# A change to a kernel

A Trainium2 kernel in Tile. Each change is traced through the code before it is run; then its result is given, and at the end why.

## The inputs

From the reference program:

~~~python
D_MODEL = 1024
BATCH = 1
SEQ = 1024
DEPTH = 1
N_META = 16
SSM_WIDTH = D_MODEL // 2
SSM_GROUP = 16
SSM_GROUPS = SSM_WIDTH // SSM_GROUP
SSM_STATE = 64
MLSTM_WIDTH = D_MODEL // 2
MLSTM_HEADS = 4
MLSTM_HEAD_DIM = MLSTM_WIDTH // MLSTM_HEADS
MLSTM_CHUNK = 64
QK_CONV = 4
FFN_DIM = 2816
FFN_CONV = 3
NORM_EPS = 1e-6
PAD_LOG_INPUT_GATE = -1e4
IN_WIDTHS = (SSM_WIDTH, MLSTM_WIDTH, MLSTM_WIDTH, MLSTM_WIDTH, MLSTM_WIDTH, MLSTM_HEADS, MLSTM_HEADS, D_MODEL, D_MODEL)
IN_SPLITS = tuple(int(s) for s in np.cumsum(IN_WIDTHS)[:-1])
N_IN = int(sum(IN_WIDTHS))
HEAD_DIM = 64
D_MIX = D_MODEL
RWKV_WIDTH = D_MIX // 2
ATTN_WIDTH = D_MIX - RWKV_WIDTH
RWKV_HEADS = RWKV_WIDTH // HEAD_DIM
ATTN_HEADS = ATTN_WIDTH // HEAD_DIM
W_LORA = max(32, int(round(1.8 * RWKV_WIDTH ** 0.5 / 32)) * 32)
A_LORA = max(32, int(round(1.8 * RWKV_WIDTH ** 0.5 / 32)) * 32)
G_LORA = max(32, int(round(0.6 * RWKV_WIDTH ** 0.8 / 32)) * 32)
ATTN_COLS = 3 * ATTN_WIDTH
def setup_inputs(seed=0):
    out = dict(first_inputs(seed))
    for name, value in second_inputs(seed + 1).items():
        if name != "x":
            out[name + "_2"] = value
    return out
def setup_inputs(seed=0):
    import zlib
    import numpy as np
    out = dict(_drawn_inputs(seed))
    spreads = {}
    factors = {}
    for name, (base, spread) in spreads.items():
        noise = np.random.default_rng([zlib.crc32(name.encode()), seed]).standard_normal(out[name].shape)
        drawn = base * np.exp(spread * noise) if base else spread * noise
        out[name] = jnp.asarray(drawn.astype(out[name].dtype))
    for name, factor in factors.items():
        out[name] = (out[name] * factor).astype(out[name].dtype)
    return out
~~~

## The kernel

This version passes the check below. Parts that the changes do not touch are left out, as marked.

~~~python
import math
from contextlib import ExitStack, contextmanager
import concourse.bass as bass
import concourse.tile as tile
from concourse import mybir
from concourse._compat import with_exitstack
F32 = mybir.dt.float32
F32R = mybir.dt.float32r
I32 = mybir.dt.int32
AF = mybir.ActivationFunctionType
ALU = mybir.AluOpType
AX = mybir.AxisListType
PSUM = bass.MemoryType.PSUM
DRAM = bass.MemoryType.DRAM
P = 128
D = 1024
KD = 8
NM = 16
T1 = 1040
T2 = 1024
NCK = 130
FF = 2816
NF = 22
EPS = 1e-6
MAGIC = 12582912.0
TWO_PI = 6.283185307179586
P1 = 6.28125
P2 = TWO_PI - P1
NEG = -1.0e30
NT = 256
# ... lines 31 to 37 stand in the diff
HF = 514
CHF = [(12, 268), (268, 526), (526, 782), (782, 1040)]
CH2 = [(0, 512), (512, 1024)]
TOK = [(0, 16)] + [(16 + 128 * i, 144 + 128 * i) for i in range(8)]
FFN_TAGS = dict(XE=3, WC=1, WU=2, RW=2, SH=6, SL=6, SS=2)
class Build:
    def __init__(self, ctx, tc, I, out, dbg=None):
        self.tc, self.nc, self.I, self.out, self.dbg = tc, tc.nc, I, out, dbg or {}
        self.const = ctx.enter_context(tc.tile_pool(name="const", bufs=1))
        self.glob = ctx.enter_context(tc.tile_pool(name="glob", bufs=1))
        self.tags = {"XHa": (self.glob, 4), "XHb": (self.glob, 4), "XLa": (self.glob, 4), "XLb": (self.glob, 4), "R": (self.glob, 1), "T": (self.glob, 3)}
        self.wp = ctx.enter_context(tc.tile_pool(name="wp", bufs=2))
        for t in ("wraw", "whi", "wlo"):
            self.tags[t] = (self.wp, 2)
        self.dr = ctx.enter_context(tc.tile_pool(name="dr", bufs=1, space=DRAM))
        self.n, self.sm, self.nsq, self.rdg = 0, None, 2, "T"
        self.turn = {"XH": 1, "XL": 1}
    def nm(self, s):
        self.n += 1
        return f"{s}_{self.n}"
    @contextmanager
    def region(self, name, **tags):
        pool = lambda n, b: self.tc.tile_pool(name=n, bufs=b, reuse_waits="tile")
        with pool(name, 1) as p, pool(name + "s", 2) as q, pool(name + "c", 1) as c:
# ... lines 62 to 64 left out
            yield
            self.tags, self.sm, self.const = old
    @contextmanager
    def then(self, outer, first, tags, second):
        with self.region(outer, Y=8), ExitStack() as a, ExitStack() as b:
# ... lines 70 to 74 left out
            yield leave
    def psum(self, ctx):
        self.pp = ctx.enter_context(self.tc.tile_pool(name="ps", bufs=1, space=PSUM))
        self.use, self.nq, self.nmm = {}, 0, 0
        self.big = [f"m{i}" for i in range(NMM)]
    def bank(self, shape, use):
        if use == "m":
            self.nmm += 1
            use = self.big[self.nmm % len(self.big)]
        return self.pp.tile(shape, F32, tag=self.use.get(use, use), name=self.nm("p" + use), bufs=1)
    def slot(self, shape, dtype=F32, name="s", tag="S"):
        if tag in self.turn:
            self.turn[tag] ^= 1
            tag += "ab"[self.turn[tag]]
        pool, n = self.tags[tag]
        return pool.tile(shape, dtype, tag=tag, name=self.nm(name), bufs=n)
    def pack(self, sizes, name="pk", tag="S"):
        t = self.slot([P, SLOT], name=name, tag=tag)
        res, o = [], 0
        for n in sizes:
            res.append(t[:, o:o + n])
# ... lines 96 to 101 left out
    def small(self, shape, dtype=F32, tag="t", bufs=None):
        return self.sm.tile(shape, dtype, tag=tag, name=self.nm(tag), bufs=bufs)
    def mm_ps(self, shape):
        return self.bank(shape, "m")
    def q_ps(self, shape):
        self.nq += 1
        if self.use:
            return self.bank(shape, f"q{self.nq % 2}")
        return self.bank(shape, f"x{self.nq % (8 - NMM)}")
# ... lines 111 to 117 left out
    def dma(self, out, in_):
        self.nc.sync.dma_start(out=out, in_=in_)
    def store(self, out, in_):
        self.nc.scalar.dma_start(out=out, in_=in_)
    def tt(self, o, a, b, op, eng=None):
        (eng or self.nc.vector).tensor_tensor(out=o, in0=a, in1=b, op=op)
    def ts(self, o, a, s1, op0, s2=None, op1=None, eng=None):
        kw = {} if op1 is None else {"op1": op1}
        (eng or self.nc.vector).tensor_scalar(out=o, in0=a, scalar1=s1, scalar2=s2, op0=op0, **kw)
    def stt(self, o, a, s, b, op0, op1):
        self.nc.vector.scalar_tensor_tensor(out=o, in0=a, scalar=s, in1=b, op0=op0, op1=op1)
    def act(self, o, a, f, **kw):
        self.nc.scalar.activation(o, a, f, **kw)
    def split(self, src, shape, name="hl", hi_eng="act", tag=("XH", "XL")):
        hi = self.slot(shape, F32R, name + "h", tag[0])
        lo = self.slot(shape, F32R, name + "l", tag[1])
        self.split_to(hi, lo, src, hi_eng)
        return hi, lo
    def split_to(self, hi, lo, src, hi_eng="act", lo_eng=None):
        if hi_eng == "act":
            self.nc.scalar.copy(hi, src)
        else:
            self.ts(hi, src, 1.0, ALU.mult, eng=self.nc.gpsimd)
        self.tt(lo, src, hi.bitcast(F32), ALU.subtract, eng=lo_eng)
    def weights(self, segs, gain=None):
        kt = max(k + s.shape[0] // P for s, k, _ in segs)
        m = max(c + s.shape[1] for s, _, c in segs)
        raw = self.wp.tile([P, kt, m], F32, tag="wraw", name=self.nm("wraw"))
# ... lines 146 to 153 left out
    def wcol(self, src, c0, m, gain=None):
# ... lines 155 to 157 left out
        nc.tensor.matmul(ps, a[0], b[0], start=start, stop=False, **kw)
        nc.tensor.matmul(ps, a[0], b[1], start=False, stop=False, **kw)
        nc.tensor.matmul(ps, a[1], b[0], start=False, stop=stop, **kw)
    def proj(self, w, rhs, chunks, sink, m0=0, m=P):
# ... lines 162 to 202 left out
    def params(self, specs):
        nc = self.nc
        res, group, rows = {}, [], 0
        def flush():
            nonlocal group, rows
            if not group:
                return
            st = self.wp.tile([P, P], F32, tag="wraw", name=self.nm("pst"))
            if rows < P:
                nc.gpsimd.memset(st, 0.0)
            r = 0
            for _, src, n in group:
                self.dma(out=st[r:r + n, :], in_=src)
                r += n
            ps = self.q_ps([P, P])
            nc.tensor.transpose(ps, st, self.ident)
            t = self.cst([P, rows], name="par")
            nc.vector.tensor_copy(t, ps[:, :rows])
            r = 0
            for name, _, n in group:
                res[name] = t[:, r:r + n]
                r += n
            group, rows = [], 0
# ... lines 226 to 244 left out
    def rstd(self, ps, w, n, out=None):
        nc = self.nc
        nb, bw = self.blocks(w)
# ... lines 248 to 259 left out
    def square_acc(self, acc, src, j, a, b, scale=1.0):
        if j == 0:
            self.act(acc[:, a:b], src, AF.Square, scale=scale)
        else:
            sq = self.small([P, 512], tag="sq", bufs=self.nsq)[:, :b - a]
            self.act(sq, src, AF.Square, scale=scale)
            self.tt(acc[:, a:b], acc[:, a:b], sq, ALU.add, eng=self.nc.gpsimd)
    def square_sum(self, ps, src, start, stop, scale=1.0):
        n = src.shape[1]
        sq = self.small([P, 264], tag="sqs", bufs=3)[:, :n] if n <= 264 else self.small([P, 512], tag="sq", bufs=self.nsq)[:, :n]
        self.act(sq, src, AF.Square, scale=scale)
        self.add_sums(ps, sq, start, stop)
    def rstd_chunk(self, out, acc, a, b, n):
        ps = self.sums_ps()
        self.add_sums(ps, acc[:, a:b], True, True)
        self.rstd(ps, b - a, n, out[:, a:b])
    def load_x(self):
# ... lines 277 to 286 left out
        for g in range(3):
            toks = TOK[3 * g:3 * g + 3]
            g0, g1 = toks[0][0], toks[-1][1]
            for k in range(KD):
# ... lines 291 to 299 left out
                else:
                    sq = self.small([P, 512], tag="sq", bufs=self.nsq)[:, :g1 - g0]
# ... lines 302 to 339 left out
        self.tt(a, ib, rhi.unsqueeze(2).to_broadcast(sh), ALU.mult, eng=g)
        self.tt(b, ib, rlo.unsqueeze(2).to_broadcast(sh), ALU.mult, eng=g)
        self.tt(t, a, b, ALU.add, eng=g)
# ... lines 343 to 346 left out
        self.tt(a, a, b, ALU.add, eng=g)
        self.ts(a, a, 3.1415925, ALU.min, -3.1415925, ALU.max, eng=g)
        self.act(sin, a, AF.Sin, scale=sgn[:, 0:1])
        self.stt(a, a, -1.0, a, ALU.mult, ALU.max)
        self.act(cos, a, AF.Sin, scale=-1.0, bias=self.hpi[:, 0:1])
    def ssm_params(self):
        nc, I, g = self.nc, self.I, self.nc.gpsimd
# ... lines 354 to 358 left out
        st = self.slot([32, 2, 2, 64], name="lst", tag="T")
# ... lines 360 to 362 left out
        ps = self.q_ps([P, 2, G])
# ... lines 364 to 369 left out
        self.dma(out=dt, in_=I["ssm_log_dt"].to_broadcast([P, G]))
# ... lines 371 to 377 left out
        ais, ain, _ = (v9(t) for t in pk[1])
# ... lines 379 to 425 left out
        self.tt(self.bb, b1, zrb, ALU.mult, eng=g)
        self.tt(bt, b2, zib, ALU.mult, eng=g)
        self.tt(self.bb, self.bb, bt, ALU.add, eng=g)
        self.tt(self.bb2, b2, zrb, ALU.mult, eng=g)
        self.tt(bt, b1, zib, ALU.mult, eng=g)
        self.tt(self.bb2, self.bb2, bt, ALU.subtract, eng=g)
# ... lines 432 to 436 left out
        self.c1, self.c2 = (g16(t) for t in self.pack([512, 512], "c12", "Y"))
# ... lines 438 to 455 left out
    def ssm_tables(self, j):
        nc, g = self.nc, self.nc.gpsimd
        gs = slice(8 * j, 8 * j + 8)
# ... lines 459 to 478 left out
        ks = t.rearrange("p a b c -> p a (b c)")[:16]
# ... lines 480 to 508 left out
        self.dma(out=du, in_=us)
# ... lines 510 to 528 left out
        self.tt(sw, sw, sin, ALU.mult, eng=g)
        self.tt(z, z, sw, ALU.add, eng=g)
# ... lines 531 to 536 left out
        self.tt(sw, sw, sin, ALU.mult, eng=g)
# ... lines 538 to 548 left out
        self.dma(out=dy, in_=sw)
# ... lines 550 to 566 left out
        self.dma(out=dst[:, F0:], in_=t[:, F0:])
# ... lines 568 to 577 left out
    def rsqrt_small(self, y, x, t):
        self.ts(y.bitcast(I32), x.bitcast(I32), -0.5, ALU.mult, 1597463007.0, ALU.add)
        for _ in range(3):
            self.tt(t, y, y, ALU.mult)
            self.stt(t, t, -0.5, x, ALU.mult, ALU.mult)
            self.stt(y, t, 1.5, y, ALU.add, ALU.mult)
# ... lines 584 to 587 left out
        ps = self.q_ps([P, 9, 2])
# ... lines 589 to 619 left out
    def gate_math(self):
# ... lines 621 to 627 left out
        self.dma(out=bg, in_=self.I["b_gates"].to_broadcast([P, 8]))
# ... lines 629 to 646 left out
        ps = self.q_ps([P, 2, n])
# ... lines 648 to 652 left out
        pt = self.q_ps([n, P])
# ... lines 654 to 670 left out
        pb = self.q_ps([P, 2, n])
# ... lines 672 to 681 left out
        self.dma(out=dm.rearrange("n h t -> (n h) t"), in_=mr)
# ... lines 683 to 688 left out
        self.act(floor, floor, AF.Exp, scale=-1.0)
# ... lines 690 to 706 left out
        self.act(th, c, AF.Tanh, scale=0.5 / s)
        self.stt(c, th, 1.0, c, ALU.add, ALU.mult)
        self.dma(out=dst, in_=c)
    def mlstm_head(self, h):
        nc, g = self.nc, self.g
        qT, kT = (self.slot([P, T1], name="qk", tag="U") for _ in range(2))
        self.dma(out=qT, in_=self.dq[0, h])
        self.dma(out=kT, in_=self.dq[1, h])
        mb = self.slot([P, T1], name="mb", tag="T")
        self.dma(out=mb[:, :16], in_=g["dm"][0:1, h, 0:16].to_broadcast([P, 16]))
        self.dma(out=mb[:, 16:].rearrange("p (n t) -> p n t", t=P),
                 in_=g["dm"][1:, h, :].unsqueeze(0).to_broadcast([P, 8, P]))
        pT = self.slot([P, T1], name="pT")
# ... lines 720 to 726 left out
        self.tt(qs, qs, qT, ALU.mult, eng=nc.gpsimd)
# ... lines 728 to 745 left out
        ss, r, f, t0 = (self.small([P, 9], tag=t) for t in ("ss", "rr", "ff", "t0"))
# ... lines 747 to 749 left out
        for i, (a, b) in enumerate(TOK):
# ... lines 751 to 756 left out
            sq = self.small([P, 512], tag="sq", bufs=self.nsq)
# ... lines 758 to 779 left out
        to = self.slot([P, T1], name="to", tag="T")
        self.dma(out=to[:, F0:], in_=self.dq[2, h][:, F0:])
# ... lines 782 to 834 left out
    def rows(self, weights, rhs, ch, acc, sink, scale, apart, between={}):
# ... lines 836 to 859 left out
    def mix_out(self, mg, leave):
# ... lines 861 to 878 left out
        def update(a, b, rp, xrs, tag):
            tot = self.sums_ps()
            for j0, xr in zip((0, 4), xrs):
                sq = self.slot([P, 4, 258], name="sq4", tag=tag)[:, :, :b - a]
# ... lines 883 to 893 left out
        def step(i):
            update(*CHF[i], rp[i], residual(*CHF[i], "U", "U"), "T")
            fx.early(CHF[i][0] - F0, CHF[i][1] - F0)
        late = []
# ... lines 898 to 909 left out
    def unit(self, fx, src, c0, dst, fine=False):
        nc, n, pool = self.nc, fx.n, self.nc.gpsimd
        r1 = self.wp.tile([P, 4, 2 * P], F32, tag="wraw", name=self.nm("wra"))
# ... lines 913 to 922 left out
        def piece(a, eng=None):
# ... lines 924 to 927 left out
        self.tt(s1, a21, a22, ALU.add, eng=pool)
        self.tt(s2, s1, a11, ALU.subtract, eng=pool)
        w["s2"] = piece(s2)
        w["s1"] = piece(s1)
        self.tt(a21, a11, a21, ALU.subtract, eng=pool)
        w["s3"] = piece(a21)
        self.tt(a12, a12, s2, ALU.subtract, eng=pool)
        w["s4"] = piece(a12)
        w["a22"] = piece(a22, pool)
        ch = [(0, 256), (256, n)] if fine or n > 512 else [(0, n)]
        acc = {}
        def prod(bank, wn, xn, start=False, stop=True):
# ... lines 940 to 971 left out
        self.nb = 0
# ... lines 973 to 994 left out
    def down(self, hid, w_down, y, last, each=None, after=None, between=None):
        nc = self.nc
        def load(f):
            g = self.slot([P, T2], name="hid", tag="T")
            self.dma(out=g, in_=hid[f])
            gh, gl, wh, wl = (self.slot(s, F32R, "dn", t) for s in ([P, T2], [P, KD, P]) for t in ("XH", "XL"))
            nc.scalar.copy(gh, g)
            self.tt(gl, g, gh.bitcast(F32), ALU.subtract, eng=nc.gpsimd)
            raw = self.wp.tile([P, KD, P], F32, tag="wraw", name=self.nm("wd")) if f % 2 else self.slot([P, KD, P], name="wd", tag="RW")
            self.dma(out=raw, in_=w_down[f * P:f * P + P, :].rearrange("f (k m) -> f k m", m=P))
            self.split_to(wh, wl, raw)
            return (gh, gl), (wh, wl)
# ... lines 1007 to 1025 left out
        nc, I, par = self.nc, self.I, self.par
# ... lines 1027 to 1030 left out
        self.dx2 = self.dram([KD, P, T2], "dx2")
# ... lines 1032 to 1077 left out
        self.dma(out=self.mixl, in_=self.I["rwkv_shift_mix_2"][:, 1664:1696].rearrange("o p -> p o"))
# ... lines 1079 to 1092 left out
    def lora_weights(self):
# ... lines 1094 to 1097 left out
        for i, nme in enumerate(("w_lora_up_2", "a_lora_up_2")):
            raw = self.slot([96, 512], name="lr", tag="V")
# ... lines 1100 to 1104 left out
    def out_gate(self):
        nc = self.nc
        self.dbon = self.dram([4, P, 2, T2], "dbon")
        raw = self.slot([96, 512], name="lr", tag="V")
        self.dma(out=raw, in_=self.I["g_lora_up_2"][0])
        lg = self.slot([96, 2, 512], F32R, "lg", "J")
        self.split_to(lg[:, 0], lg[:, 1], raw)
        for a, b in CH2:
            raw = self.slot([96, 512], name="gr", tag="V")
# ... lines 1114 to 1138 left out
        self.dma(out=self.dlora[:P], in_=l1)
        l2 = self.shifted(1664, 32, self.mixl[:, 0:1])
        self.act(l2, l2, AF.Tanh, scale=0.5)
        self.dma(out=self.dlora[P:], in_=l2)
    def lora_part(self, part):
        nc = self.nc
        raw = self.slot([64, NT], name="lrw", tag="V")
        self.dma(out=raw, in_=self.dlora[:64, NT * part:NT * part + NT])
# ... lines 1147 to 1175 left out
    def removal(self, j, k):
        nc = self.nc
        kk, sq, rn = (self.slot([P, T2], name="rm", tag="A") for _ in range(3))
# ... lines 1179 to 1185 left out
        self.act(sq, sq, AF.Exp, scale=-0.5)
        self.stt(rn, rn, -0.5, sq, ALU.mult, ALU.mult)
        self.tt(rn, rn, sq, ALU.mult, eng=nc.gpsimd)
        self.stt(rn, rn, 1.5, sq, ALU.add, ALU.mult)
        self.tt(kk, kk, rn, ALU.mult)
        self.dma(out=self.drkv[3, j], in_=kk)
    def rwkv_unit(self, u, sl):
# ... lines 1193 to 1195 left out
        ch = lambda t: t.rearrange("p q (c t) -> p q c t", t=32)
        V, tw, cs, sq, rn, ta, kk = (self.slot([P, 2, NT], name="pr", tag="V") for _ in range(7))
# ... lines 1198 to 1214 left out
        self.act(tw, cs, AF.Exp, scale=rate)
        self.act(cs, cs, AF.Exp, scale=-rate)
# ... lines 1217 to 1224 left out
        ps = self.q_ps([P, 2, NT])
        nc.tensor.matmul(ps, self.blk, rn, start=True, stop=True)
        self.tt(sq, ps, V, ALU.mult)
        self.dma(out=self.dbon[2 * g:2 * g + 2, :, 0, t0:t0 + NT].rearrange("q p t -> p q t"), in_=sq)
# ... lines 1229 to 1235 left out
        for e in range(2):
            r = slice(64 * e, 64 * e + 64)
            ps = self.q_ps([P, 4, 3, 32])
            for k in range(2):
                for q in range(2):
                    for c in range(4):
                        o = ps[32 * c:32 * c + 32, 2 * k + q]
                        t = slice(128 * k + 32 * c, 128 * k + 32 * c + 32)
                        at = dict(start=True, stop=True, tile_position=(64 * e, 32 * c))
# ... lines 1245 to 1252 left out
        for X, o in ((kk, LR.rearrange("p k h i c -> p (k h) i c")[:, :, 0, :64]), (ta, LR.rearrange("p k h i c -> p (k h) i c")[:, :, 1, :64]), (K, KT)):
# ... lines 1254 to 1275 left out
    def rwkv_maps(self, unit):
# ... lines 1277 to 1280 left out
        for k in range(2):
# ... lines 1282 to 1284 left out
            nc.scalar.copy(LR[:, k, :, 0], ps)
        maps = []
        for k in range(2):
            A = self.slot([96, 4, 4, 96], name="A", tag="A")
            by = lambda t: t.rearrange("p c (q e) t -> p e q c t", e=2)
            nc.scalar.copy(A.rearrange("p c h t -> p (c h) t")[:64, :, :64], self.ident[:64, :64].unsqueeze(1).to_broadcast([64, 16, 64]))
            for c in range(4):
                self.dma(out=A[64:, c, :, :64], in_=KT[32 * c:32 * c + 32, 4 * k:4 * k + 4])
            for e in range(2):
                r = slice(64 * e, 64 * e + 64)
                ps = self.map_ps([P, 2, 4, 32])
                for q in range(2):
                    nc.scalar.copy(by(A)[:64, e, q, :, 64:], R[r, q, 128 * k:128 * k + 128].rearrange("p (c t) -> p c t", t=32))
                    for c in range(4):
                        t = slice(128 * k + 32 * c, 128 * k + 32 * c + 32)
# ... lines 1300 to 1302 left out
            for c in range(4):
                r = slice(32 * c, 32 * c + 32)
# ... lines 1305 to 1308 left out
            yield A, wd
    def map_ps(self, shape):
        self.nmp += 1
        return self.bank(shape, ("c1", "m2")[self.nmp % 2])
    def rwkv_state(self, g, c):
        st = self.rstate.setdefault(g, {})
        if c not in st and c < T2 // 32:
            st[c] = self.small([96, 4, 64], tag=f"ST{g}", bufs=3)
            self.dma(out=st[c][64:96], in_=self.dvn[32 * c:32 * c + 32, 2 * g:2 * g + 2, :].rearrange(
                "t q (e v) -> t (q e) v", e=2))
            if c == 0:
                self.nc.gpsimd.memset(st[c][:64], 0.0)
        return st.get(c)
    def rwkv_chain(self, u, k, A, wd):
        nc = self.nc
        part, g = u // 2, u % 2
        yv = self.small([P, 2, P], tag="yv", bufs=2)
        with self.tc.high_priority():
            for c in range(4):
# ... lines 1328 to 1332 left out
                nxt = self.rwkv_state(g, cg + 1)
# ... lines 1334 to 1336 left out
                if nxt is not None:
                    self.tt(nxt[:64].rearrange("p (q e) v -> p q e v", q=2), ps[:64].rearrange("p (q e) v -> p q e v", q=2),
                            wd[:, :, cc].unsqueeze(3).to_broadcast([64, 2, 2, 64]), ALU.mult)
                nc.scalar.copy(yv[32 * c:32 * c + 32], ps[64:].rearrange("p (q e) v -> p q (e v)", q=2))
                self.rstate[g].pop(cg)
        t0 = NT * part + 128 * k
        self.dma(out=self.dyn[t0:t0 + P, 2 * g:2 * g + 2, :], in_=yv)
# ... lines 1344 to 1346 left out
    def rwkv(self):
        self.xt = self.small([P, 8, P], tag="xt", bufs=1)
        self.nc.gpsimd.memset(self.xt, 0.0)
        self.cp = self.bank([96, 2, 4, 64], "c0")
        prev, chains = None, []
        for u in range(NU + 1):
# ... lines 1353 to 1359 left out
            if prev:
                for k, m in enumerate(self.rwkv_maps(prev)):
                    chains.append((u - 1, k) + m)
                    if len(chains) > 2:
                        self.rwkv_chain(*chains.pop(0))
# ... lines 1365 to 1367 left out
    def rwkv_out(self, g, part):
        nc, par, pool = self.nc, self.par, self.nc.gpsimd
        t0 = NT * part
        nb = NT // P
        n = 4 * nb
        yn = self.slot([P, nb, 2, P], name="yn", tag="V")
        self.dma(out=yn, in_=self.dyn[t0:t0 + NT, 2 * g:2 * g + 2, :].rearrange("(t p) q v -> p t q v", p=P))
        y = yn.rearrange("p t q (e v) -> p (t q e) v", v=64)
        s, m, r, t = (self.small([P, n], tag=f"gn{i}", bufs=1) for i in range(4))
        nc.vector.tensor_reduce(out=s, in_=y, axis=AX.X, op=ALU.add)
        self.ts(m, s, 1.0 / 64.0, ALU.mult)
        self.tt(y, y, m.unsqueeze(2).to_broadcast([P, n, 64]), ALU.subtract)
        sq = self.slot([P, n, 64], name="sq", tag="V")
        self.act(sq, y, AF.Square)
        nc.vector.tensor_reduce(out=s, in_=sq, axis=AX.X, op=ALU.add)
        self.ts(m, s, 1.0 / 64.0, ALU.mult, 64e-5, ALU.add)
        self.rsqrt_small(r, m, t)
        self.tt(y, y, r.unsqueeze(2).to_broadcast([P, n, 64]), ALU.mult, eng=pool)
        for q in range(2):
            j = 2 * g + q
# ... lines 1388 to 1394 stand in the diff
            self.stt(b, ps.rearrange("p i t -> p (i t)"), par["ln_x_w"][:, j:j + 1], b, ALU.mult, ALU.add)
            self.stt(b, b, par["ln_x_b"][:, j:j + 1], bon[:, 1], ALU.add, ALU.mult)
            h, l = self.yr[j]
# ... lines 1398 to 1416 stand in the diff
            for j in range(4):
                w = self.wcol(self.I["w_in_2"][0], 1696 + 512 * i + j * P, P)
                t = self.slot([P, T2], name="at", tag="T")
                self.proj(w, self.x, CH2, lambda ci, a, b, ps: self.tt(t[:, a:b], ps, self.rs[:, a:b], ALU.mult))
                self.dma(out=self.dqkv[i, j], in_=t)
            if i < 2:
                self.rotary(i)
    def rotary_tables(self):
        nc, pool = self.nc, self.nc.gpsimd
        ii = self.small([P, 4], I32, tag="ii", bufs=1)
        ff = self.small([P, 5], tag="ff", bufs=1)
        pool.iota(ii[:, 0:1], pattern=[[0, 1]], base=0, channel_multiplier=1)
        for i, m in enumerate((7, 8, 112)):
# ... lines 1430 to 1435 left out
        fh = self.small([P, 1], F32R, tag="fh", bufs=1)
        nc.vector.tensor_copy(fh, ff[:, 3:4])
        self.tt(ff[:, 4:5], ff[:, 3:4], fh.bitcast(F32), ALU.subtract)
        w = self.slot([P, 5, P], name="rw", tag="A")
        it = w[:, 0].bitcast(I32)
# ... lines 1441 to 1444 left out
        t = self.small([P, 2, P], tag="rot", bufs=1)
# ... lines 1446 to 1448 left out
    def rotary(self, i):
        rows = self.dqkv[i].rearrange("j (h d) (b t) -> b d (j h) t", h=2, t=P)
        a, b = (self.slot([P, 8, P], name="ro", tag="T") for _ in range(2))
# ... lines 1452 to 1456 left out
        self.tt(b, b, self.sin.to_broadcast([P, 8, P]), ALU.mult, eng=self.nc.gpsimd)
# ... lines 1458 to 1460 left out
    def attn_mask(self):
        self.maskT = self.distance_mask([[1, T2]], 0, -1)
        self.mask = self.slot([P, T2], name="mask", tag="L")
        for h in range(2):
            ps = self.q_ps([P, 4, P])
            for i in range(4):
                d = 7 - 4 * h - i
                self.nc.tensor.transpose(ps[:, i], self.maskT[:, d * P:d * P + P], self.ident)
            self.nc.scalar.copy(self.mask[:, 512 * h:512 * h + 512], ps.rearrange("p i t -> p (i t)"))
    def distance_mask(self, pattern, base, cm):
# ... lines 1471 to 1473 left out
        di, bi = new("di", I32, "J"), new("bi", I32, "T")
# ... lines 1475 to 1491 left out
        return m
    def attn_tiles(self):
        pool = self.nc.gpsimd
        self.kl, self.qm = ([self.slot([P, T2], F32R, n, t) for t in ("XHa", "XHa", "A")] for n in ("kl", "qm"))
        self.vx = [self.slot([P, 8, 2, 65], name="vx", tag="XLa") for _ in range(2)]
        for kl in self.kl:
            self.ts(kl[64:66], self.ones[64:66, 0:1].to_broadcast([2, T2]), 1.0, ALU.mult, eng=pool)
# ... lines 1499 to 1521 stand in the diff
            nch = 1 if w <= 512 else 2
            for n in range(nch):
                a, b = n * (w // nch), (n + 1) * (w // nch)
                bb = max(b, 256)
                ps = self.mm_ps([P, bb - a])
# ... lines 1527 to 1625 stand in the diff
        for j in range(4):
            raw = self.slot([P, T2], name="yr", tag="YR")
            self.dma(out=raw, in_=self.dy[j])
            ys.append(self.split(raw, [P, T2], "ys", tag=("V", "XL")))
        acc = self.slot([P, T2], name="acc", tag="R")
        self.dx3 = self.dram([KD, P, T2], "dx3")
        x = []
        for j in range(KD):
            x.append(self.slot([P, T2], name="xr", tag="Y"))
            self.dma(out=x[j], in_=self.dx2[j])
        weights = lambda j: self.wcol(self.I["w_out_2"][0][4 * P:], j * P, P)
        def sink(j, a, b, ps):
            t = x[j][:, a:b]
            self.tt(t, t, ps, ALU.add)
            self.store(out=self.dx3[j, :, a:b], in_=t)
            return t
        most = lambda ch, *a: self.rows(weights, ys, ch, acc, sink, 1.0, *a)
        fx = Halves(self, x, n, self.par["ffn_norm_gain"])
        ch = [(a, a + 256) for a in range(0, T2, 256)]
        rs = most(ch[:2], False)
        def step(i):
            fx.scale(*ch[i], rs[i])
            fx.early(*ch[i])
        rs += most(ch[2:], True, {1: lambda: step(0), 3: lambda: step(1)})
        leave()
        for i in (2, 3):
            fx.scale(*ch[i], rs[i])
            fx.front(ch[i][0] - n, ch[i][1] - n)
        fx.back()
        return fx
    def ffn2(self, fx):
        nc, I, par = self.nc, self.I, self.par
        w = I["w_ffn_up_2"][0]
        hid = self.hidden(fx, w[:, :FF], w[:, FF:], par["ffn_conv_w"], par["ffn_conv_b"], AF.Silu)
        y = [self.slot([P, T2], name="y", tag="Y") for _ in range(KD)]
        g = self.slot([P, D], name="g", tag="WC")
        self.dma(out=g, in_=I["final_norm_gain_2"].unsqueeze(0).to_broadcast([P, D]))
# ... lines 1663 to 1668 left out
        def after(a, b):
            for i in range(a // P, b // P):
                o = self.slot([P, D], name="o", tag="XE")
                ss, m, r, t = (self.small([P, 2], tag=f"fn{i}", bufs=2) for i in range(4))
                pss = []
                for h in range(2):
                    ps = self.q_ps([P, 4, P])
                    for k in range(4):
                        nc.tensor.transpose(ps[:, k, :], y[4 * h + k][:, i * P:i * P + P], self.ident)
                    pss.append(ps.rearrange("p k d -> p (k d)"))
                    self.act(o[:, 512 * h:512 * h + 512], pss[h], AF.Square, accum_out=ss[:, h:h + 1])
                m, r, t = m[:, :1], r[:, :1], t[:, :1]
                self.tt(m, ss[:, :1], ss[:, 1:], ALU.add)
                self.ts(m, m, 1.0 / D, ALU.mult, EPS, ALU.add)
                self.rsqrt_small(r, m, t)
                for h in range(2):
                    c = slice(512 * h, 512 * h + 512)
# ... lines 1686 to 1688 left out
class Halves:
    def __init__(self, B, x, n, gain):
        self.B, self.x, self.n, self.gain, self.op, self.tmp = B, x, n, gain, {}, None
    def scale(self, a, b, rs):
        for k in range(KD):
            t = self.x[k][:, a:b]
            self.B.stt(t, t, self.gain[:, k:k + 1], rs, ALU.mult, ALU.mult)
    def put(self, name, k, tag, src, a, b, eng=None):
        op = self.op.setdefault(name, [])
        if k == len(op):
            t = self.B.slot([P, 2, self.n], F32R, name, tag)
            op.append((t[:, 0], t[:, 1]))
        self.B.split_to(op[k][0][:, a:b], op[k][1][:, a:b], src, lo_eng=eng)
    def early(self, a, b):
        for i, (name, tag) in enumerate((("x11", "XH"), ("x21", "XL"))):
            for k in range(4):
                self.put(name, k, tag, self.x[2 * k + i][:, a:b], a, b, self.B.nc.gpsimd)
    def front(self, a, b):
        B, n, pool = self.B, self.n, self.B.nc.gpsimd
        if self.tmp is None:
            self.tmp = B.slot([P, 2, 2, 258], name="t12", tag="WC")
            u, v = (B.slot([P, 2, n], name="t34", tag="WU") for _ in range(2))
# ... lines 1711 to 1713 left out
        for k in range(4):
            x11, x12, x21, x22 = (self.x[2 * k + i][:, h * n + a:h * n + b] for i in range(2) for h in range(2))
            t1, t2 = (self.tmp[:, k % 2, i, :b - a] for i in range(2))
            B.tt(t1, x12, x11, ALU.subtract)
            B.tt(t2, x22, t1, ALU.subtract)
            self.put("t2", k, "XH", t2, a, b)
            self.put("t1", k, "XL", t1, a, b)
            B.tt(self.t3[k][:, a:b], x22, x12, ALU.subtract, eng=pool)
            B.tt(self.t4[k][:, a:b], x21, t2, ALU.subtract, eng=pool)
# ... lines 1723 to 1728 left out
def block1(B, leave):
    B.load_x()
    B.x = list(zip(B.xh, B.xl))
# ... lines 1732 to 1743 left out
def block2(B):
    B.rstate = {}
    B.nsq = 2
    B.dy = B.dram([4, P, T2], "dy2")
    with B.region("b2m", A=3, J=2, B=2, K=6, L=3, V=7, U=1):
        B.use = {t: f"x{i}" for i, t in enumerate(("q0", "q1", "a", "c0", "c1"))}
        B.big, B.nmp = ["m0", "m1"], 0
# ... lines 1751 to 1754 left out
        B.attn_mask()
        B.out_gate()
        B.rkv(0)
        B.rwkv()
        B.attn_in()
        B.attn_tiles()
        B.yr = [tuple(B.slot([P, T2], F32R, "yr", t) for t in ("XHb", "XLb")) for _ in range(4)]
        for part in range(T2 // NT):
# ... lines 1763 to 1769 stand in the diff
def emit(tc, I, out, dbg=None):
    with ExitStack() as ctx:
        B = Build(ctx, tc, I, out, dbg)
        B.constants()
        B.psum(ctx)
        B.par = B.params([
            ("g_mix_pre", I["g_mix_pre"][0].rearrange("(k p) -> k p", p=P), 8),
            ("g_mix_post", I["g_mix_post"][0].rearrange("(k p) -> k p", p=P), 8),
# ... lines 1778 to 1800 left out
        with B.then("y1", "b1", dict(S=10, U=2), "f1") as leave:
# ... lines 1802 to 1823 left out
~~~

## The check

Each version is built for the chip and then run in the instruction-level simulator with its race detector on. The run must end, and the outputs must be finite and agree with the reference within bounds. A version can fail by a data race, a semaphore race, a deadlock, NaN or inf, wrong values, a read of memory that it has not written, or a refusal by the build. The simulator fills memory that was never written with NaN and refuses most reads of bytes that still belong to an earlier tile. Tile gives a tile its slot at its first write; tiles of one tag take their slots in the order in which the code first writes them, while other ready work may be reordered; a deadlock over slots is found when the kernel is built. The race detector takes semaphore waits and drains, with what follows from them, as order. Queue order serves between TensorE's matmuls and transposes, except in the row-tile case below; on another engine it does not order a compute instruction's write after an earlier compute instruction's read, whatever the distance. It also counts as data races, when nothing orders them, two engines on one PSUM bank and 32-partition quadrant, reads included; two matmuls from different row tiles of one tiling mode into one bank and quadrant; and two Pool instructions in which different Q7 cores both read or both write the same 16 partitions, the cores being counted from each operand's start partition. A wait on an engine's compute instruction covers its earlier compute instructions. Most reads of SBUF or PSUM bytes last written under another tensor's name are refused, padding included.

## Change 1, to the kernel above

~~~diff
--- before.py
+++ after.py
@@ -31,7 +31,7 @@
 NC = NT // 32
 NU = 2 * T2 // NT
 SLOT = 1056
-FREE = 1
+FILL = 30
 NMM = 3
 CH1 = [(0, 352), (352, 696), (696, 1040)]
 F0 = 12
@@ -1388,7 +1388,7 @@
             bon = self.slot([P, 2, NT], name="bon", tag="V")
             nc.vector.tensor_copy(bon[:, 0, :1], yn[:, 0, q, :1])
             self.dma(out=bon, in_=self.dbon[j, :, :, t0:t0 + NT])
-            ps = self.q_ps([P, nb, P])
+            ps = self.bank([P, nb, P], "q1")
             for i in range(nb):
                 nc.tensor.transpose(ps[:, i, :], yn[:, i, q], self.ident)
             b = bon[:, 0]
@@ -1398,19 +1398,30 @@
             self.split_to(h[:, t0:t0 + NT], l[:, t0:t0 + NT], b, lo_eng=pool)
             self.dump("yr", b, lambda o: o[j][:, t0:t0 + NT])
     def mix_rwkv(self):
-        w = self.I["w_out_2"][0][:4 * P]
+        wo = self.I["w_out_2"][0][:4 * P]
+        def load(j):
+            raw, h, l = (self.slot([P, 4, P], dt, "wo", "V") for dt in (F32, F32R, F32R))
+            self.dma(out=raw, in_=wo[:, j * P:j * P + P].rearrange("(k p) m -> p k m", p=P))
+            return raw, h, l
+        nxt = load(0)
+        yield
+        self.split_to(nxt[1], nxt[2], nxt[0])
+        yield
         for j in range(KD):
-            raw, h, l = (self.slot([P, 4, P], dt, "wo", "V") for dt in (F32, F32R, F32R))
-            self.dma(out=raw, in_=w[:, j * P:j * P + P].rearrange("(k p) m -> p k m", p=P))
-            self.split_to(h, l, raw)
+            (_, h, l), nxt = nxt, load(j + 1) if j + 1 < KD else None
             for a, b in CH2:
                 x = self.slot([P, 512], name="xo", tag="K")
                 self.dma(out=x, in_=self.dx2[j, :, a:b])
                 ps = self.bank([P, 512], "q1")
                 for k, (yh, yl) in enumerate(self.yr):
                     self.mm3(ps, (h[:, k], l[:, k]), (yh[:, a:b], yl[:, a:b]), k == 0, k == 3)
-                self.tt(x, x, ps, ALU.add)
-                self.store(out=self.dx2[j, :, a:b], in_=x)
+                    def later(x=x, ps=ps, j=j, a=a, b=b):
+                        self.tt(x, x, ps, ALU.add)
+                        self.store(out=self.dx2[j, :, a:b], in_=x)
+                    if k == 1 and a and nxt:
+                        yield lambda w=nxt: self.split_to(w[1], w[2], w[0])
+                    else:
+                        yield later if k == 3 else None
     def attn_in(self):
         self.dqkv = self.dram([3, 4, P, T2], "dqkv")
         for i in range(3):
@@ -1499,23 +1510,28 @@
         for vx in self.vx:
             pool.memset(vx[:, :, :, 64:], 1.0)
         self.dmx = self.dram([8, 2, 8, P], "dmx")
-    def attn_max(self, j, e, hd):
+    def attn_heads(self, h):
         nc, pool = self.nc, self.nc.gpsimd
-        h = 2 * j + e
-        r = slice(64 * e, 64 * e + 64)
+        j, r = h // 2, slice(64 * (h % 2), 64 * (h % 2) + 64)
         kl, qm = self.kl[h % 3], self.qm[h % 3]
         qq, kk = (self.slot([P, T2], F32R, n, t) for n, t in (("qq", "A" if h % 3 > 1 else "whi"), ("kk", "J" if h % 3 > 1 else "wlo")))
-        hd[h] = qq, kk
-        for i, t in ((0, qq), (1, kk)):
-            raw = self.slot([P, T2], name="raw", tag="wraw")
+        self.hd[h] = qq, kk
+        raws = [self.slot([P, T2], name="raw", tag="wraw") for _ in range(2)]
+        for i, raw in enumerate(raws):
             for o in (0, 64):
                 self.dma(out=raw[o:o + 64], in_=self.dqkv[i, j][r])
-            nc.scalar.copy(t, raw)
-            if i == 0:
-                nc.scalar.copy(qm[:64], raw[:64])
-                self.tt(qq[64:], raw[64:], qq[64:].bitcast(F32), ALU.subtract, eng=pool)
-            else:
-                self.tt(kl[:64], raw[:64], kk[:64].bitcast(F32), ALU.subtract, eng=pool)
+        yield
+        nc.scalar.copy(qq, raws[0])
+        self.tt(qq[64:], raws[0][64:], qq[64:].bitcast(F32), ALU.subtract, eng=pool)
+        yield
+        nc.scalar.copy(kk, raws[1])
+        self.tt(kl[:64], raws[1][:64], kk[:64].bitcast(F32), ALU.subtract, eng=pool)
+        yield
+        nc.scalar.copy(qm[:64], raws[0][:64])
+        yield
+    def attn_max(self, h):
+        nc = self.nc
+        kl, qm, (qq, kk) = self.kl[h % 3], self.qm[h % 3], self.hd[h]
         mx = self.small([P, 9], tag="mx", bufs=2)
         for i in range(8):
             w = (i + 1) * P
@@ -1527,99 +1543,161 @@
                 qs = slice(i * P, i * P + P)
                 nc.tensor.matmul(ps, qq[:, qs], kk[:, a:bb], start=True, stop=False)
                 nc.tensor.matmul(ps, qm[:64, qs], kl[:64, a:bb], start=False, stop=True)
-                nc.vector.tensor_tensor_reduce(
+                yield lambda ps=ps, i=i, n=n, nch=nch, a=a, b=b: nc.vector.tensor_tensor_reduce(
                     out=ps[:, :b - a], in0=ps[:, :b - a], in1=self.mask[:, (7 - i) * P + a:(7 - i) * P + b], scale=1.0,
                     scalar=mx[:, 8:9] if n else -3.0e38, op0=ALU.add, op1=ALU.max,
                     accum_out=mx[:, i:i + 1] if n == nch - 1 else mx[:, 8:9])
-                yield
         pt = self.mm_ps([8, P])
         nc.tensor.transpose(pt, mx[:, :8], self.ident)
-        mh = self.small([8, 2, P], F32R, tag="mh", bufs=1)
-        self.act(mh[:, 0], pt, AF.Copy, scale=-1.0)
-        self.stt(mh[:, 1], pt, -1.0, mh[:, 0].bitcast(F32), ALU.mult, ALU.subtract)
-        self.dma(out=self.dmx[h].rearrange("r i t -> i r t"), in_=mh.bitcast(F32))
-        self.dma(out=qm[64:66].bitcast(F32), in_=self.dmx[h].rearrange("r i t -> r (i t)"))
+        def later():
+            mh = self.small([8, 2, P], F32R, tag="mh", bufs=1)
+            self.act(mh[:, 0], pt, AF.Copy, scale=-1.0)
+            self.stt(mh[:, 1], pt, -1.0, mh[:, 0].bitcast(F32), ALU.mult, ALU.subtract)
+            self.dma(out=self.dmx[h].rearrange("r i t -> i r t"), in_=mh.bitcast(F32))
+            self.dma(out=qm[64:66].bitcast(F32), in_=self.dmx[h].rearrange("r i t -> r (i t)"))
+        yield later
     def attn_values(self, j):
-        vT = self.slot([P, T2], name="vT", tag="wraw")
+        vT = self.slot([P, T2], name="vT", tag="U")
         self.dma(out=vT, in_=self.dqkv[2, j])
+        yield
+        yield
         for h in range(2):
             ps = self.bank([P, 4, P], "q0")
             for i in range(4):
                 b = 4 * h + i
                 self.nc.tensor.transpose(ps[:, i, :], vT[:, b * P:b * P + P], self.ident)
-            self.nc.scalar.copy(self.vx[j % 2][:, 4 * h:4 * h + 4, :, :64], ps.rearrange("p i (e v) -> p i e v", e=2))
-    def attn_sum(self, j, e, hd):
+            yield lambda: self.nc.scalar.copy(self.vx[j % 2][:, 4 * h:4 * h + 4, :, :64], ps.rearrange("p i (e v) -> p i e v", e=2))
+    def attn_norm(self, j, on, st):
         nc, pool = self.nc, self.nc.gpsimd
-        kl, qm, vx = self.kl[(2 * j + e) % 3], self.qm[(2 * j + e) % 3], self.vx[j % 2]
-        qq, kk = hd.pop(2 * j + e)
-        if e == 0:
-            self.attn_values(j)
-            self.on = self.slot([P, 8, 2, 64], name="on", tag="XLa"), self.small([P, 2, 8, 2], tag="as", bufs=2)
-        on, st = self.on
-        for ch in range(2):
-            po = self.bank([P, 4, 65], ("a", "c0")[ch])
-            b = 512 * ch + 512
-            last = b // P - 1
-            for k in range(last + 1):
-                a = max(512 * ch, k * P)
-                aa = min(a, b - 256)
-                ps = self.mm_ps([P, b - aa])
-                ks = slice(k * P, k * P + P)
-                nc.tensor.matmul(ps, kk[:, ks], qq[:, aa:b], start=True, stop=False)
-                nc.tensor.matmul(ps, kl[:66, ks], qm[:66, aa:b], start=False, stop=True)
-                if k % 2 == 0:
-                    pT2 = self.slot([P, T2], name="pT", tag="T")
-                pT = pT2[:, 512 * (k % 2):512 * (k % 2) + b - a]
-                self.tt(pT, ps[:, a - aa:], self.maskT[:, a - k * P:b - k * P], ALU.add)
-                self.act(pT, pT, AF.Exp, scale=0.125)
-                for i in range(a // P, b // P):
-                    nc.tensor.matmul(po[:, i - 4 * ch], pT[:, i * P - a:i * P - a + P], vx[:, k, e],
-                                     start=k == 0 and i == 4 * ch, stop=k == last)
-                if k < last:
-                    yield
-            bs = slice(4 * ch, 4 * ch + 4)
-            nc.scalar.copy(on[:, bs, e], po[:, :, :64])
-            nc.scalar.copy(st[:, 0, bs, e:e + 1], po[:, :, 64:])
-            yield
-        if e == 0:
-            return
         ss, den = st[:, 1], st[:, 0]
         sq = self.slot([P, 8, 2, 64], name="sqa", tag="R")
         self.act(sq, on, AF.Square)
-        nc.vector.tensor_reduce(out=ss, in_=sq, axis=AX.X, op=ALU.add)
-        f, t = (self.small([P, 8, 2], tag=n, bufs=2) for n in ("af", "at"))
         self.tt(den, den, den, ALU.mult)
         self.ts(den, den, 64.0 * EPS, ALU.mult)
+        yield
+        yield lambda: nc.vector.tensor_reduce(out=ss, in_=sq, axis=AX.X, op=ALU.add)
+        f, t = (self.small([P, 8, 2], tag=n, bufs=2) for n in ("af", "at"))
         self.tt(ss, ss, den, ALU.add)
         self.ts(ss, ss, 1.0 / 64.0, ALU.mult)
-        self.rsqrt_small(f, ss, t)
+        yield
+        self.ts(f.bitcast(I32), ss.bitcast(I32), -0.5, ALU.mult, 1597463007.0, ALU.add)
+        for _ in range(3):
+            self.tt(t, f, f, ALU.mult)
+            self.stt(t, t, -0.5, ss, ALU.mult, ALU.mult)
+            yield
+            self.stt(f, t, 1.5, f, ALU.add, ALU.mult)
         self.tt(on, on, f.unsqueeze(3).to_broadcast([P, 8, 2, 64]), ALU.mult, eng=pool)
+        yield
+        yield
         y = self.slot([P, T2], name="yat", tag="R")
         g = self.par["attn_norm_gain"][:, j:j + 1]
         for ch in range(2):
             pb = self.bank([P, 4, P], "q0")
             for i in range(4):
                 nc.tensor.transpose(pb[:, i], on[:, 4 * ch + i].rearrange("p e v -> p (e v)"), self.ident)
-            self.act(y[:, 512 * ch:512 * ch + 512], pb.rearrange("p i t -> p (i t)"), AF.Copy, scale=g)
+            yield lambda: self.act(y[:, 512 * ch:512 * ch + 512], pb.rearrange("p i t -> p (i t)"), AF.Copy, scale=g)
         self.dump("yattn", y, lambda o: o[j])
         self.dma(out=self.dy[j], in_=y)
     def attn(self):
-        hd = {}
-        heads = [(j, e) for j in range(4) for e in range(2)]
-        for h in heads[:2]:
-            for _ in self.attn_max(*h, hd):
-                pass
-        for i, h in enumerate(heads):
-            if i == FREE:
-                self.big = ["m0", "m1", "m2", "c1"]
-            mx = self.attn_max(*heads[i + 2], hd) if i + 2 < len(heads) else None
-            for n, _ in enumerate(self.attn_sum(*h, hd)):
-                for _ in range(2 if n % 2 else 1):
-                    if mx:
-                        next(mx, None)
-            if mx:
-                for _ in mx:
-                    pass
+        nc = self.nc
+        self.hd, self.big = {}, ["m0", "m1"]
+        pieces = [(h, ch, k) for h in range(8) for ch in range(2) for k in range(4 * ch + 4)]
+        late, side = [], []
+        def span(ch, k):
+            a, b = max(512 * ch, k * P), 512 * ch + 512
+            return a, min(a, b - 256), b
+        def score(p):
+            h, ch, k = pieces[p]
+            kl, qm, (qq, kk) = self.kl[h % 3], self.qm[h % 3], self.hd[h]
+            a, aa, b = span(ch, k)
+            ps = self.bank([P, b - aa], ("m2", "c1")[p % 2])
+            ks = slice(k * P, k * P + P)
+            nc.tensor.matmul(ps, kk[:, ks], qq[:, aa:b], start=True, stop=False)
+            nc.tensor.matmul(ps, kl[:66, ks], qm[:66, aa:b], start=False, stop=True)
+            return ps
+        def masked(p, ps):
+            h, ch, k = pieces[p]
+            a, aa, b = span(ch, k)
+            if k % 2 == 0:
+                self.pT2 = self.slot([P, T2], name="pT", tag="T")
+            pT = self.pT2[:, 512 * (k % 2):512 * (k % 2) + b - a]
+            self.tt(pT, ps[:, a - aa:], self.maskT[:, a - k * P:b - k * P], ALU.add)
+            return pT
+        def gather(p, pT):
+            h, ch, k = pieces[p]
+            j, e = h // 2, h % 2
+            a, _, b = span(ch, k)
+            if k == 0:
+                self.po = self.bank([P, 4, 65], ("a", "c0")[ch])
+            if (ch, k, e) == (0, 0, 0):
+                self.on = self.slot([P, 8, 2, 64], name="on", tag="XLa"), self.small([P, 2, 8, 2], tag="as", bufs=2)
+            last = b // P - 1
+            for i in range(a // P, b // P):
+                nc.tensor.matmul(self.po[:, i - 4 * ch], pT[:, i * P - a:i * P - a + P], self.vx[j % 2][:, k, e],
+                                 start=k == 0 and i == 4 * ch, stop=k == last)
+            if k == last:
+                po, (on, st) = self.po, self.on
+                bs = slice(4 * ch, 4 * ch + 4)
+                def later():
+                    nc.scalar.copy(on[:, bs, e], po[:, :, :64])
+                    nc.scalar.copy(st[:, 0, bs, e:e + 1], po[:, :, 64:])
+                late.append(later)
+                if ch and e:
+                    side.append(self.attn_norm(j, on, st))
+        def step(g):
+            f = next(g, False)
+            if f:
+                late.append(f)
+            return f is not False
+        def flush():
+            while late:
+                late.pop(0)()
+        def run(*gs):
+            gs = list(gs)
+            while gs:
+                gs = [g for g in gs if step(g)]
+                flush()
+        fill = self.mix_rwkv()
+        with self.tc.manual_schedule(engines={mybir.EngineType.PE, mybir.EngineType.DVE, mybir.EngineType.Activation}):
+            for h in range(2):
+                run(self.attn_heads(h))
+                run(self.attn_max(h))
+            run(self.attn_values(0))
+            ps, w, pT = score(0), None, None
+            heads = mx = None
+            for p in range(len(pieces) + 1):
+                h, s = p // 12, p % 12
+                live = p < len(pieces)
+                if s == 0 and mx:
+                    run(mx)
+                if s == 0 and h < 6:
+                    heads, mx = self.attn_heads(h + 2), None
+                if s == 4:
+                    mx = None
+                    if h < 6:
+                        run(heads)
+                        mx = self.attn_max(h + 2)
+                    if h % 2 and h < 7:
+                        side.append(self.attn_values(h // 2 + 1))
+                was, ps = ps, score(p + 1) if p + 1 < len(pieces) else None
+                w = masked(p, was) if live else None
+                if s < 4 and h < 6:
+                    step(heads)
+                for _ in range(2 - s % 2 if mx else 0):
+                    step(mx)
+                if live:
+                    self.act(w, w, AF.Exp, scale=0.125)
+                if pT is not None:
+                    gather(p - 1, pT)
+                pT = w
+                if side and not step(side[0]):
+                    side.pop(0)
+                if p >= FILL:
+                    step(fill)
+                flush()
+            run(fill)
+            for g in side:
+                run(g)
     def mix_out2(self, leave):
         nc, n = self.nc, T2 // 2
         ys = []
@@ -1763,7 +1841,6 @@
             for g in range(2):
                 B.rwkv_out(g, part)
         B.attn()
-        B.mix_rwkv()
     B.use, B.big = {}, [f"m{i}" for i in range(NMM)]
     with B.then("y2", "m2", dict(V=4, YR=4), "f2") as leave:
         B.ffn2(B.mix_out2(leave))
~~~

### Trace

1. Hunks in order.
 - Constants: `FREE` goes, `FILL = 30` comes in.
 - `rwkv_out`: the transposes into `ps` move from alternating `q_ps` to bank "q1" (mapped to x1).
 - `mix_rwkv`: becomes a generator. Tags V (7) and K (6), bank q1, DRAM `dx2`. Loads run one column block ahead.
 - `attn_heads`: split out of `attn_max`. Both `raw` tiles (tag wraw, 2) are loaded first. Writes `qq`, `kk`, `kl`, `qm`.
 - `attn_max`: yields its reduction as a lambda; tiles `mx`, `mh`; banks m0 and m1.
 - `attn_values`: `vT` moves to tag U (1); bank q0; the copy into `vx` is deferred.
 - `attn_norm`: the tail of the old `attn_sum` as a generator. Tiles `on`, `st`, `sq` and `y` (tag R, 1); bank q0.
 - `attn`: one loop over 96 pieces under `manual_schedule` for PE, DVE and Activation, with lists `late` and `side`. Score banks m2/c1, output banks a/c0.
 - `block2`: the `B.mix_rwkv()` call is removed, since `fill` now runs inside `attn`.

2. `rwkv_out` on one bank. Each `ps` is read by `stt` into `b` before the next j writes the tile, and a tag of one slot makes the next transpose wait for that read. That only serialises.

3. `mix_rwkv`, slots. The first step does `load(0)` and the second splits it. At j=0, `load(1)` takes a raw slot. `split_to(w[1], w[2], w[0])` for block 1 comes in the second chunk at k == 1, so h1 and l1 make six tiles of 7. At j=1, raw2 takes the seventh slot or a released one. h2 and l2 are first written after every j=0 matmul has been issued, so slots come free from work already in the stream. At j=7, `nxt` is None and the branch falls to the plain yield. Does each `h`, `l` exist before its matmul? Yes: the split lambda is flushed in the iteration that yields it, two k steps before the next j.

4. `mix_rwkv`, bank q1 and counts. At k == 3 the generator yields `later`, flushed at the foot of the same iteration, so the bank is read out before the next chunk's first matmul is issued. Steps: 2 + 8·2·4 = 66. Iterations with p >= 30: 30..96, which is 67, and `run(fill)` sweeps any remainder. Each `x=x, ps=ps` is bound by default argument, so no late binding spoils it.

5. `attn_heads` against the ring of three. For head h+2, the writes to `kl[(h+2)%3]` fall at s = 0..3 of head h. The last reader of that entry is head h-1, whose final score is issued at p = 12h-2. So it is already in the stream. `qq`/`kk` in whi/wlo have two slots: h=0,1, then h=3 reuses head 0's slot after its gathers and scores. For h=2 `qq` uses A, where `kl` and `qm` hold one each of 3, and `kk` uses J. `raws` use both wraw slots, and the previous pair has its last read in the fourth step.

6. `attn_max` pacing. Reductions: 4 blocks of one chunk plus 4 of two = 12 yields, then the transpose step. From s = 4 to 11, `2 - s % 2` gives 2,1,2,1,2,1,2,1 = 12. At the next head's s = 0, `run(mx)` does the thirteenth, `mh` and the DMA into `qm[64:66]`. Two steps in one iteration use m0 and m1 once each, and both reductions are flushed before either bank is taken again. Score banks: `score(p + 1)` uses `("m2", "c1")[(p+1) % 2]`, whose previous content was read by `masked(p - 1)` one iteration before. No cycle there.

7. `masked` and `pT`. One T tile serves two k. Three slots, with gather one piece behind, so the tile two pairs back is finished before it is needed. `self.pT2` persists across the even/odd pair, and every ch starts at k = 0.

8. `attn_values` timing. values(1) is appended at h=1, s=4, i.e. p = 16. Steps: p=16 the DMA, 17 empty, 18 and 19 the two transposes with their copies flushed, 20 exhausted and popped. Head 2's first gather comes at p = 25, so `vx[1]` is complete. The lambda reads `h` and `ps` late, but it is flushed before the generator advances. Earlier users of tag U in this region lie in left-out lines; nothing printed says one is live here.

9. `attn_norm` start. Which writes fill `on` before `self.act(sq, on, AF.Square)`? `on` is `[P, 8, 2, 64]`, and its quarters come from `later`: `nc.scalar.copy(on[:, bs, e], po[:, :, :64])`. For j=0 the gathers with k == last are pieces 3 (ch 0, e 0), 11 (ch 1, e 0), 15 (ch 0, e 1) and 23 (ch 1, e 1). Piece 23 is gathered at p = 24.

10. Iteration p = 24 in order. `gather(23, pT)` issues the matmuls into c0, runs `late.append(later)`, and then, as `ch and e` holds, `side.append(self.attn_norm(j, on, st))`. Next comes `if side and not step(side[0])`. By step 8 `side` was empty, so `side[0]` is this new generator, and `next(g)` runs its body to the first yield. That traces `self.act(sq, on, AF.Square)` and `self.tt(den, den, den, ALU.mult)`. Only afterwards does `flush()` trace the two copies.

11. Does anything delay that first step? `attn_norm` has no yield ahead of the Square; `step` has no guard; `late` is not flushed between gather and the side step. The Activation engine is under manual schedule, so code order stands, and Tile's dependencies come from traced order: the copy becomes a write after the Square's read. So the Square reads all 8·2·64 columns while `on[:, 4:8, 1]` (256 columns per partition) has not been written under this tile. The same holds for `st[:, 0, 4:8, 1]` in `den`.

12. What lies in those bytes? `on` sits in tag XLa of the global pool, a ring used before by other tiles; `vx` takes two of its four slots. The unwritten quarter is either another tile's data or never-written fill. Both are refused or NaN at the Square itself. Were the read let through, `den` would be squared before the final copy overwrote it, giving wrong norms as well; but the read comes first.

13. Remaining places. `y` and `sq` share the single R slot in order: `sq` is read by the deferred reduction before `y` is first written. At p = 96, `live` is false and `gather(95)` repeats the same pattern for j = 3. No slot cycle shows in the printed lines.

14. Weighing. No build-time deadlock or operand violation was found, and the bank handoffs close. The read of `on[:, 4:8, 1]` before its copy is certain on every schedule, first at p = 24. The forecast is a refused read of unwritten or stale bytes; NaN is the nearest alternative.

Verdict before the run: it reads memory that it has not written, or goes out of bounds (chance of passing: 4 in 100).

### Result

The version read memory that it had not written, or went out of bounds.

~~~text
RuntimeError: Attempt to read data for sbuf tensor as_3217_22885 (id: 2115) accessed memory that's potentially conflicting with
  - idx_114_492 (line 101, 
~~~

## Trying a fix

Steps 10 and 11 found this fault. The message's `as_3217_22885` is the `st` tile, read by the `den` multiply before `later` fills its last quarter; the text is cut after `idx_114_492`. One leading yield in `attn_norm` lets `flush()` run first, for every j.

~~~diff
--- before.py
+++ after.py
@@ -1570,4 +1570,5 @@
     def attn_norm(self, j, on, st):
         nc, pool = self.nc, self.nc.gpsimd
+        yield
         ss, den = st[:, 1], st[:, 0]
         sq = self.slot([P, 8, 2, 64], name="sqa", tag="R")
~~~

The step taken at p = 24 now emits nothing; `flush()` writes the last quarters of `on` and `st`, and the Square and `den` follow at p = 25. At p = 96 the same holds before `run(g)`. The generator takes 12 steps, p = 24 to 35, clear of the next `attn_values` at p = 40, so q0 and R keep their order. What remains is a second fault behind this one, such as a live tile under tag U. Chance of passing: 85 in 100.

The patched version passed the check.

The run confirms that one empty first step of `attn_norm` suffices in the simulator, and the feared clash under tag U did not show; that fear rested on left-out lines. The patched version was not run on a chip. It cures the fault: the final copies are now traced before their readers. Each norm gives up one iteration, and `late`, `side` and the pacing stay. The printed code shows no further place to mend.

## Why change 1 failed

The deciding rule is the check's: most reads of bytes that still belong to an earlier tile are refused, the `den` multiply's read of `st` here included. Tile orders accesses as they are traced, so a copy traced after its reader becomes a write that follows the read. Before the change nothing was deferred: `attn_sum` traced both `nc.scalar.copy` lines of each chunk directly, ahead of the Square and the multiply.

By the code a chip would be harmed too (not run): that quarter's squares come from stale bytes, and the late copy restores unsquared, unscaled denominators.

The trace in hindsight. The forecast was right. Steps 9 to 11 decided it, and their pieces, the iteration and the place of `flush()` recount correctly.

Step 12's "refused or NaN at the Square itself" is not the read that the message reports: the refused read is of `st`, which the Square never reads; its first reader is the `den` multiply on the Vector queue, while the Square reads `on` on the Activation queue.

The result settles the doubt between NaN and refusal for `st` only. For `on` the message says nothing. Step 13's repeat at p = 96 is the same fault, and the patched version covers it with the same `yield`. Step 8 rests partly on left-out lines for earlier users of tag U; the passing run shows no fault there.

To carry over. When writes are moved into a deferred list, find where the list is flushed and check that no code traced before that flush reads those bytes, the first step of a generator started in the same iteration included.
